# A change to a kernel

A Trainium2 kernel in Tile. Each change is traced through the code before it is run; then its result is given, and at the end why.

## The inputs

From the reference program:

~~~python
D_MODEL = 1024
BATCH = 1
SEQ = 512
DEPTH = 1
POOL_WINDOWS = (2, 4, 8, 16)
POOL_GROUPS = 4
POOL_W = D_MODEL // 2
POOL_GC = POOL_W // POOL_GROUPS
HEAD_DIM = 64
B_HEADS = 8
B_W = B_HEADS * HEAD_DIM
IDX_HEADS = 8
IDX_DIM = 32
DSA_TOPK = 256
C_HEADS = 8
C_KV_GROUPS = 2
C_W = C_HEADS * HEAD_DIM
KVW = C_KV_GROUPS * HEAD_DIM
CMP_LEN = 32
CMP_STRIDE = 16
SLC_LEN = 64
SLC_N = 16
WIN = 512
FORCE_BONUS = 1e4
N_BRANCH = 3
QBLK = 128
LN_EPS = 1e-5
NEG = -1e30
ALPHA = (2 * DEPTH) ** 0.25
BETA = (8 * DEPTH) ** -0.25
IN_WIDTHS = (POOL_W, POOL_W,
             B_W, HEAD_DIM, HEAD_DIM, B_W,
             IDX_HEADS * IDX_DIM, IDX_DIM, IDX_HEADS,
             C_W, KVW, KVW, KVW, KVW, KVW, KVW,
             C_HEADS * 3, C_W,
             N_BRANCH * D_MODEL)
N_IN = sum(IN_WIDTHS)
kernel_name = "hybrid_pool_dsa_nsa_deepnorm"
_drawn_inputs = setup_inputs
def setup_inputs(seed: int = 0) -> dict:
    key = jax.random.key(seed)
    ks = jax.random.split(key, 19)
    nrm = lambda k, shape, s: jax.random.normal(k, shape, jnp.float32) * s
    L, D = DEPTH, D_MODEL
    return {
        "x": nrm(ks[0], (BATCH, SEQ, D), 1.0),
        "w_in": nrm(ks[1], (L, D, N_IN), D ** -0.5),
        "b_in": nrm(ks[2], (L, N_IN), 0.02),
        "pool_w": nrm(ks[3], (L, POOL_GROUPS, POOL_GC, POOL_GC), POOL_GC ** -0.5),
        "pool_b": nrm(ks[4], (L, POOL_GROUPS, POOL_GC), 0.02),
        "pool_scale": 1.0 + nrm(ks[5], (L, POOL_W), 0.02),
        "cmp_pos_k": nrm(ks[6], (L, CMP_LEN, HEAD_DIM), 0.1),
        "cmp_pos_v": nrm(ks[7], (L, CMP_LEN, HEAD_DIM), 0.1),
        "cmp_w1_k": nrm(ks[8], (L, CMP_LEN * HEAD_DIM, HEAD_DIM), (CMP_LEN * HEAD_DIM) ** -0.5),
        "cmp_w2_k": nrm(ks[9], (L, HEAD_DIM, HEAD_DIM), HEAD_DIM ** -0.5),
        "cmp_w1_v": nrm(ks[10], (L, CMP_LEN * HEAD_DIM, HEAD_DIM), (CMP_LEN * HEAD_DIM) ** -0.5),
        "cmp_w2_v": nrm(ks[11], (L, HEAD_DIM, HEAD_DIM), HEAD_DIM ** -0.5),
        "w_proj_a": nrm(ks[12], (L, POOL_W, D), POOL_W ** -0.5 * BETA),
        "w_proj_b": nrm(ks[13], (L, B_W, D), B_W ** -0.5 * BETA),
        "w_proj_c": nrm(ks[14], (L, C_W, D), C_W ** -0.5 * BETA),
        "w_o": nrm(ks[15], (L, D, D), D ** -0.5 * BETA),
        "ln_g": 1.0 + nrm(ks[16], (L, D), 0.02),
        "ln_b": nrm(ks[17], (L, D), 0.02),
    }
def setup_inputs(seed=0):
    import zlib
    import numpy as np
    out = dict(_drawn_inputs(seed))
    spreads = {}
    factors = {'b_in': 8.0,
     'pool_b': 8.0,
     'pool_scale': 8.0,
     'cmp_pos_k': 8.0,
     'cmp_pos_v': 8.0,
     'cmp_w1_k': 8.0,
     'cmp_w2_k': 8.0,
     'cmp_w1_v': 4.354,
     'cmp_w2_v': 4.023,
     'w_proj_b': 3.043,
     'w_proj_c': 2.923,
     'ln_g': 2.86,
     'ln_b': 2.874}
    for name, (base, spread) in spreads.items():
        noise = np.random.default_rng([zlib.crc32(name.encode()), seed]).standard_normal(out[name].shape)
        drawn = base * np.exp(spread * noise) if base else spread * noise
        out[name] = __import__('jax').numpy.asarray(drawn.astype(out[name].dtype))
    for name, factor in factors.items():
        out[name] = (out[name] * factor).astype(out[name].dtype)
    return out
~~~

## The kernel

This version passes the check below.

~~~python
from contextlib import ExitStack
import concourse.bass as bass
import concourse.tile as tile
from concourse import mybir
from concourse._compat import with_exitstack
F32 = mybir.dt.float32
F32R = mybir.dt.float32r
BF = mybir.dt.bfloat16
F16 = mybir.dt.float16
AF = mybir.ActivationFunctionType
OP = mybir.AluOpType
AX = mybir.AxisListType
PSUM = bass.MemoryType.PSUM
S = 512
D = 1024
NT = S // 128
KT = D // 128
NEG = -1e30
MARK = -3e38
PSC = 2.0 ** 14
ALPHA = 2.0 ** 0.25
NV = 320
I_IQ, I_KK, I_CQ, I_KC, I_VC, I_CZ, I_BQ, I_BZ, I_AX, I_AZ, I_G = (
    1, 3, 5, 9, 10, 11, 15, 19, 23, 27, 31)
NTILES = I_G + 24
SMALL = (("posk", 32), ("posv", 32), ("pool_b", 4), ("pool_scale", 4), ("bmask", 4), ("rcnt", 16), ("rowv", 1),
         ("mcmp", 128), ("ident", 128))
EARLY = (0, I_KK)
@with_exitstack
def trunk(ctx, tc, a, out, dbg=None):
    nc = tc.nc
    dbg = dbg or (lambda *_: None)
    cp = ctx.enter_context(tc.tile_pool(name="cp", bufs=1))
    bp = ctx.enter_context(tc.tile_pool(name="bp", bufs=1))
    sp = ctx.enter_context(tc.tile_pool(name="sp", bufs=2))
    pd = ctx.enter_context(tc.tile_pool(name="pd", bufs=3, space=PSUM))
    pq = ctx.enter_context(tc.tile_pool(name="pq", bufs=4, space=PSUM))
    pv = ctx.enter_context(tc.tile_pool(name="pv", bufs=1, space=PSUM))
    BUFS = {"x": 8, "wst": 2, "wh": 3, "wl": 3, "s": 2, "p": 2, "pt": 2, "t": 16, "ks": 2, "b": 6}
    def big(tag, name, dt=F32, shape=(128, 2, 512)):
        return bp.tile(list(shape), dt, tag=tag, name=name, bufs=BUFS[tag])
    def sm(name, n=8, bufs=4):
        return sp.tile([128, n], F32, tag=name, name=name, bufs=bufs)
    def dps(name):
        return pd.tile([128, 512], F32, tag="pd", name=name)
    def qps(name):
        return pq.tile([128, 512], F32, tag="pq", name=name)
    def f(ap):
        return ap.bitcast(F32)
    def split(h, l, src):
        nc.scalar.activation(h, src, AF.Copy)
        nc.vector.tensor_sub(l, src, f(h))
    def mm3(ps, wh, wl, rh, rl, start, stop):
        nc.tensor.matmul(ps, wh, rh, start=start, stop=False)
        nc.tensor.matmul(ps, wh, rl, start=False, stop=False)
        nc.tensor.matmul(ps, wl, rh, start=False, stop=stop)
    def const(name):
        t = cp.tile(list(a[name].shape), F32, name=name)
        nc.sync.dma_start(t, a[name])
        return t
    small = {}
    def load_small():
        t, o = const("small"), 0
        for name, n in SMALL:
            small[name] = t[:, o:o + n]
            o += n
    POOL = [False]
    def load_w(src, n, tag="w"):
        st = big("wst", f"{tag}_st", F32, (128, 1024))[:, :n]
        h = big("wh", f"{tag}_h", F32R, (128, 1024))
        l = big("wl", f"{tag}_l", F32R, (128, 1024))
        with tc.high_priority():
            (nc.gpsimd if POOL[0] else nc.sync).dma_start(st, src)
            nc.scalar.activation(h[:, :n], st, AF.Copy)
            eng = nc.gpsimd if POOL[0] else nc.vector
            eng.tensor_sub(l[:, :n], st, f(h[:, :n]))
        return h, l
    idle = big("b", "idle", BF, (128, 512))
    nc.vector.memset(idle, 0.0)
    ps = qps("idle")
    for _ in range(8):
        nc.tensor.matmul(ps, idle[:, :128], idle, start=True, stop=True)
    xh = [big("x", f"xh{i}", F32R) for i in range(4)]
    xl = [big("x", f"xl{i}", F32R) for i in range(4)]
    early = {}
    xst = [big("pt", f"xst{i}", F32, (128, 4, 512)) for i in range(2)]
    def load_x(k):
        st = xst[k // 4][:, k % 4]
        dma = nc.sync.dma_start(st, a["xT"][:, k, :])
        split(xh[k // 2][:, k % 2, :], xl[k // 2][:, k % 2, :], st)
        return dma
    def load_early(i, c, n):
        if i not in early:
            early[i] = [big(t, f"w{i}{c}", d, (128, 1024)) for t, c, d in (
                ("s", "s", F32), ("t", "h", F32R), ("t", "l", F32R))]
        s = slice(c * 1024 // n, (c + 1) * 1024 // n)
        st, h, l = early[i]
        nc.sync.dma_start(st[:, s], a["wt"][i][:, s])
        split(h[:, s], l[:, s], st[:, s])
    bias = const("bias")
    with tc.high_priority():
        for k in "a01b23c4d567":
            if k in "abcd":
                load_early(EARLY["abcd".index(k) % 2], "abcd".index(k) // 2, 2)
            else:
                dma = load_x(int(k))
    ctx.enter_context(tc.issue_after(dma.ins))
    def X(part, k, s0=0, s1=S):
        return (xh, xl)[part][k // 2][:, k % 2, s0:s1]
    bhalf = cp.tile([128, NTILES], F32, name="bhalf")
    nc.vector.tensor_scalar(bhalf, bias, 0.5, None, op0=OP.mult)
    def dense(i, s0=0, ps=None):
        wh, wl = early[i][1:] if i in early else load_w(a["wt"][i], 1024, f"w{i}")
        ps = (ps or dps)(f"d{i}")
        n = S - s0
        for k in range(KT):
            w = slice(k * 128, k * 128 + 128)
            mm3(ps[:, :n], wh[:, w], wl[:, w], X(0, k, s0), X(1, k, s0), k == 0, k == KT - 1)
            yield
        return ps[:, :n], bias[:, i:i + 1]
    def hi(dst, src, b):
        nc.scalar.activation(dst, src, AF.Identity, bias=b)
    def lo(dst, src, b, h):
        nc.vector.scalar_tensor_tensor(dst, src, b, f(h), op0=OP.add, op1=OP.subtract)
    LOW, UPP = slice(0, 64), slice(64, 128)
    def keystack(name, ps, b, r, kk=None):
        o = LOW if r == UPP else UPP
        kk = big("t", name, F32R) if kk is None else kk
        with tc.high_priority():
            hi(kk[r, 0], ps[r], b[r])
            lo(kk[r, 1], ps[r], b[r], kk[r, 0])
        nc.gpsimd.tensor_copy(kk[o], f(kk[r]))
        return kk
    KS = {}
    def keypair(g):
        ps, b = yield from dense(I_KK + g, ps=dps if g else qps)
        KS[g] = big("ks", f"ks{g}", F32R, (128, 2, 544))
        keystack(f"ks{g}", ps, b, LOW, KS[g][:, :, 32:])
        return KS[g], keystack(f"kw{g}", ps, b, UPP)
    def queries(i, name):
        ps, b = yield from dense(i)
        q = big("t", name, F32R)
        with tc.high_priority():
            for hh, r in enumerate((LOW, UPP)):
                hi(q[r, hh], ps[r], b[r])
            for hh, r, o in ((0, LOW, UPP), (1, UPP, LOW)):
                lo(q[o, hh], ps[r], b[r], q[r, hh])
        return q
    VH = cp.tile([128, NT, 320], F16, name="vh")
    VL = cp.tile([128, NT, 320], F16, name="vl")
    IW = cp.tile([128, NT, 8], F32, name="iw")
    GS = cp.tile([128, NT, 24], F32, name="gs")
    vscale = cp.tile([128, 1], F32, name="vscale")
    yscale = cp.tile([128, 1], F32, name="yscale")
    WV = []
    def values_load():
        for c in range(4):
            st = big("ppss"[c], f"wvst{c}", F32, (128, 2, NV))
            h = big("t", f"wvh{c}", F32R, (128, 2, NV))
            l = big("t", f"wvl{c}", F32R, (128, 2, NV))
            with tc.high_priority():
                nc.sync.dma_start(st, a["wve"][:, 2 * c:2 * c + 2, :])
                split(h, l, st)
            WV.append((h, l))
        return
        yield
    def values():
        bve = big("b", "bve", F32, (128, NV))
        nc.sync.dma_start(bve, bass.AP(tensor=a["bve"].tensor, offset=a["bve"].offset, ap=[[0, 128], [1, NV]]))
        vv = [big("s", f"v32{i}", F32, (128, 2, NV)) for i in range(2)]
        mx = sm("vmx", NT, 1)
        for ts in ((0, 1, 2), (3,)):
            ps = {t: qps(f"ve{t}")[:, :NV] for t in ts}
            for k in range(KT):
                for t in ts:
                    mm3(ps[t], X(0, k, t * 128, t * 128 + 128), X(1, k, t * 128, t * 128 + 128),
                        WV[k // 2][0][:, k % 2, :], WV[k // 2][1][:, k % 2, :], k == 0, k == KT - 1)
                    yield
            for t in ts:
                v = vv[t // 2][:, t % 2]
                nc.vector.tensor_add(v, ps[t], bve)
                nc.vector.tensor_reduce(mx[:, t:t + 1], v, AX.X, OP.max, apply_absolute_value=True)
        VS.extend((vv, mx))
    VS = []
    def vscales():
        vv, mx = VS
        nc.vector.tensor_reduce(mx[:, :1], mx, AX.X, OP.max)
        vm = qps("vmt")[:, :128]
        nc.tensor.transpose(vm, mx[:, :1].to_broadcast([128, 128]), small["ident"])
        e2 = sm("ve2", 1, 1)
        nc.vector.tensor_reduce(e2, vm, AX.X, OP.max)
        nc.vector.tensor_scalar(e2, e2, 2.0 ** -100, None, op0=OP.max)
        eb = sp.tile([128, 1], mybir.dt.uint32, name="eb", bufs=1)
        nc.vector.tensor_scalar(eb, e2.bitcast(mybir.dt.uint32), 0x7F800000, None, op0=OP.bitwise_and)
        nc.vector.reciprocal(vscale, eb.bitcast(F32))
        nc.vector.tensor_scalar(vscale, vscale, 2.0 ** 13, None, op0=OP.mult)
        nc.vector.tensor_scalar(yscale, eb.bitcast(F32), 2.0 ** -14 / PSC, None, op0=OP.mult)
        for i in range(2):
            t, v = slice(2 * i, 2 * i + 2), vv[i]
            nc.scalar.activation(VH[:, t], v, AF.Copy, scale=vscale)
            nc.vector.scalar_tensor_tensor(VL[:, t], v, vscale, VH[:, t], op0=OP.mult, op1=OP.subtract)
        yield
    KI = cp.tile([128, 512], F32R, name="ki")
    QI, KB, negm = [], [], {}
    def dsa_keys():
        ps, b = yield from dense(0, ps=qps)
        hi(KI[64:96], ps[64:96], b[64:96])
        lo(KI[96:128], ps[64:96], b[64:96], KI[64:96])
        nc.gpsimd.tensor_copy(KI[0:64], f(KI[64:128]))
        gw = big("b", "gw", F32, (128, 512))
        hi(gw[96:128], ps[96:128], b[96:128])
        KB.append(keystack("kb", ps, b, LOW))
        gt = cp.tile([128, NT, 32], F32, name="gt")
        gw = gw.rearrange("p (j q r) -> p q j r", j=NT, q=4)
        for q in range(4):
            nc.vector.transpose(gt[32 * q:32 * q + 32], gw[96:128, q])
        nc.vector.tensor_scalar(IW, gt[:, :, :8], 8 ** -0.5 * 32 ** -0.5, None, op0=OP.mult)
        nc.scalar.activation(GS, gt[:, :, 8:], AF.Tanh, scale=0.5)
        nc.vector.tensor_scalar(GS, GS, 1.0, PSC * 0.5, op0=OP.add, op1=OP.mult)
    def index_queries(i):
        ps, b = yield from dense(I_IQ + i, s0=128, ps=dps if i else qps)
        for hh in range(4):
            if hh % 2 == 0:
                q2 = big("t", f"qi{i}{hh}", F32R)
            q = q2[:, hh % 2, :384]
            r = [slice(32 * (hh ^ z), 32 * (hh ^ z) + 32) for z in range(4)]
            l, o = (r[2], r[3]) if hh % 2 == 0 else (r[3], r[2])
            nc.gpsimd.memset(f(q[o]), 0.0)
            hi(q[r[0]], ps[r[0]], b[r[0]])
            lo(q[l], ps[r[0]], b[r[0]], q[r[0]])
            nc.scalar.activation(q[r[1]], f(q[r[0]]), AF.Copy)
            QI.append(q)
    def index_scores(j):
        n = (j + 1) * 128
        acc = cp.tile([128, n], F32, name=f"acc{j}")
        for h in range(8):
            ps = qps(f"is{j}{h}")[:, :n]
            nc.tensor.matmul(ps, QI[h][:, (j - 1) * 128:j * 128], KI[:, :n], start=True, stop=True)
            rel = big("b", "rel", F32, (128, 512))[:, :n]
            nc.scalar.activation(rel, ps, AF.Relu)
            if h == 0:
                nc.vector.tensor_scalar(acc, rel, IW[:, j, 0:1], None, op0=OP.mult)
            else:
                nc.vector.scalar_tensor_tensor(acc, rel, IW[:, j, h:h + 1], acc, op0=OP.mult, op1=OP.add)
            yield
        dg = acc[:, j * 128:n]
        nc.vector.tensor_add(dg, dg, cmask[:, 384:512])
        dbg(f"score{j}", acc)
        negm[j] = acc
    def topk_round(j):
        m8 = sm("m8", 8, 6)
        nc.vector.max(m8, negm[j])
        nc.vector.match_replace(negm[j], m8, negm[j], MARK)
    def topk_end(j):
        nc.vector.tensor_scalar(negm[j], negm[j], MARK, NEG, op0=OP.not_equal, op1=OP.mult)
        dbg(f"negm{j}", negm[j])
    KCH = cp.tile([128, 2, 32], F32R, name="kch")
    KCL = cp.tile([128, 2, 32], F32R, name="kcl")
    VC = [cp.tile([128, 2, 4, 64], BF, name=f"vc{p}") for p in range(3)]
    CP = {}
    def compress_in(i, nm):
        pos = small["pos" + nm]
        w1s = big("s", "w1s", F32, (128, 16, 64))
        w1h = big("t", "w1h", F32R, (128, 16, 64))
        w1l = big("t", "w1l", F32R, (128, 16, 64))
        nc.sync.dma_start(w1s, a["w1" + nm])
        split(w1h, w1l, w1s)
        ps, b = yield from dense(i)
        bk = big("s", "bk", F32, (128, 2, 31, 16))
        for g in range(2):
            r = (LOW, UPP)[g]
            for hf in range(2):
                nc.vector.scalar_tensor_tensor(
                    bk[64 * hf:64 * hf + 64, g],
                    ps[r, 16 * hf:16 * hf + 496].rearrange("p (n l) -> p n l", l=16), b[r],
                    pos[r, None, 16 * hf:16 * hf + 16].to_broadcast([64, 31, 16]),
                    op0=OP.add, op1=OP.add)
        bh = big("t", "bkh", F32R, (128, 62, 16))
        bl = big("t", "bkl", F32R, (128, 62, 16))
        split(bh, bl, bk.rearrange("p g n l -> p (g n) l"))
        CP[nm] = w1h, w1l, bh, bl
    def compress_w2(nm, m):
        w2s = big("b", "w2s", F32, (64, m))
        w2h, w2l = (cp.tile([64, m], F32R, name=n + nm) for n in ("w2h", "w2l"))
        nc.sync.dma_start(w2s, a["w2" + nm])
        split(w2h, w2l, w2s)
        return w2h, w2l
    def compress_mid(nm):
        w1h, w1l, bh, bl = CP[nm]
        ps = dps("cp" + nm)[:64, :62]
        for l in range(16):
            mm3(ps, w1h[:, l, :], w1l[:, l, :], bh[:, :, l], bl[:, :, l], l == 0, l == 15)
            if l % 4 == 3:
                yield
        th = sp.tile([64, 62], F32, name="th", bufs=1)
        nc.scalar.activation(th, ps, AF.Tanh, scale=0.5)
        z = big("b", "hz", F32, (64, 2, 4, 32))
        nc.vector.memset(z, 0.0)
        for g in range(2):
            c = slice(31 * g, 31 * g + 31)
            nc.vector.scalar_tensor_tensor(z[:, g, :, :31], th[:, None, c].to_broadcast([64, 4, 31]), 1.0,
                                           ps[:, None, c].to_broadcast([64, 4, 31]), op0=OP.add, op1=OP.mult)
        zh = big("b", "hth", F32R, (64, 2, 4, 32))
        zl = big("b", "htl", F32R, (64, 2, 4, 32))
        split(zh, zl, z)
        CP[nm] = zh, zl
    def compress_k():
        HH, HL, w2h, w2l = CP["k"] + W2[0]
        ps = dps("kc")[:, :64].rearrange("p (g n) -> p g n", g=2)
        mm3(ps, w2h, w2l, HH[:, :, 0, :], HL[:, :, 0, :], True, True)
        nc.scalar.activation(KCH, ps, AF.Copy, scale=0.5)
        nc.vector.scalar_tensor_tensor(KCL, ps, 0.5, f(KCH), op0=OP.mult, op1=OP.subtract)
        compressed_keys(0)
        yield
    def compressed_keys(g):
        for z, k in enumerate((KCH, KCL)):
            nc.gpsimd.tensor_copy(KS[g][:, z, :32], f(k[:, g]))
    def compress_v():
        HH, HL, w2h, w2l = CP["v"] + W2[1]
        bmask = small["bmask"]
        v32 = sp.tile([128, 2, 64], F32, name="vc32", bufs=1)
        ps = dps("vc")[:, :128].rearrange("p (g d) -> p g d", g=2)
        for g in range(2):
            mm3(ps[:, g], HH[:, g].rearrange("p r n -> p (r n)"), HL[:, g].rearrange("p r n -> p (r n)"),
                w2h, w2l, True, True)
        nc.vector.tensor_scalar(v32, ps, vscale, 0.5, op0=OP.mult, op1=OP.mult)
        for p in range(3):
            v1 = sp.tile([128, 2, 64], BF, name="vc1", bufs=2)
            nc.vector.tensor_copy(v1, v32)
            if p < 2:
                nc.vector.tensor_sub(v32, v32, v1)
            for g in range(2):
                nc.vector.tensor_mul(VC[p][:, g], v1[:, g, None, :].to_broadcast([128, 4, 64]),
                                     bmask[:, :, None].to_broadcast([128, 4, 64]))
        yield
    def silu2(i, dst):
        ps, b = yield from dense(i)
        z = big("b", "z", F32, (128, 512))
        with tc.high_priority():
            nc.scalar.activation(dst, ps, AF.Tanh, scale=0.5, bias=bhalf[:, i:i + 1])
            hi(z, ps, b)
        nc.vector.scalar_tensor_tensor(dst, dst, 1.0, z, op0=OP.add, op1=OP.mult)
    class Unit:
        def __init__(self, nm, acc, j, Q, K, mask, vs, gate, cmp=None):
            self.nm, self.acc, self.j, self.Q, self.K = nm, acc, j, Q, K
            self.mask, self.vs, self.gate, self.cmp = mask, vs, gate, cmp
            self.nsub = 1 if j < (1 if cmp else 2) else 2
            self.pt = None
        def front(self, u):
            nm, j, Q, K, gate = self.nm, self.j, self.Q, self.K, self.gate
            n, nk = (j + 1) * 128, j + 1
            nsub = self.nsub
            nh = 4 // nsub
            nb, den = sm("nb", 4), sm("den", 4)
            cmp = self.cmp
            if cmp and u == 0:
                cmp.begin(j, Q, K)
            c, w = (0, slice(0, n)) if not cmp else (32, slice(0, n + 32)) if j < NT - 1 else (0, slice(32, n + 32))
            hb, m = nh // 2, c + n
            sc = []
            for b in range(2):
                ps = qps("qk" + nm)
                for i in range(b * hb, b * hb + hb):
                    e = u * nh + i
                    q = Q[e // 2][:, e % 2, j * 128:(j + 1) * 128]
                    o = (i % hb) * m
                    sc.append(ps[:, o + c:o + m])
                    for z in range(2):
                        nc.tensor.matmul(ps[:, o:o + m], q, K[:, z, w], start=z == 0, stop=z == 1)
                for i in range(b * hb, b * hb + hb):
                    nc.vector.tensor_tensor_reduce(sc[i], sc[i], self.mask, -0.125, 3e38, OP.add, OP.min,
                                                   nb[:, i:i + 1])
                    if c:
                        cmp.score(u * nh + i, ps[:, (i % hb) * m:(i % hb) * m + 32])
                for i in range(b * hb, b * hb + hb):
                    nc.scalar.activation(sc[i], sc[i], AF.Exp, scale=-1.0, bias=nb[:, i:i + 1],
                                         accum_out=den[:, i:i + 1])
                yield
            r = sm("r", 4)
            nc.vector.reciprocal(r[:, :nh], den[:, :nh])
            if gate is None:
                nc.vector.tensor_scalar(r[:, :nh], r[:, :nh], PSC, None, op0=OP.mult)
            else:
                nc.vector.tensor_mul(r[:, :nh], r[:, :nh], gate[:, u * nh:(u + 1) * nh])
            p = big("p", "p" + nm, F16, (128, 2, nh, n))
            for b in range(2):
                for i in range(b * hb, b * hb + hb):
                    nc.scalar.activation(p[:, 0, i], sc[i], AF.Copy, scale=r[:, i:i + 1])
                for i in range(b * hb, b * hb + hb):
                    self.last = nc.vector.scalar_tensor_tensor(p[:, 1, i], sc[i], r[:, i:i + 1], p[:, 0, i],
                                                               op0=OP.mult, op1=OP.subtract)
            if cmp and u == nsub - 1:
                cmp.probs()
            m = 2 * nh * nk
            if u == 0:
                self.pt = big("pt", "pt" + nm, F16, (128, nsub * m, 128))
            nc.sync.dma_start_transpose(self.pt[:, u * m:(u + 1) * m, :], p.rearrange("p z i n -> p (z i n)"))
        def back(self, first):
            if self.nsub == 1:
                pw = self.pt.rearrange("p (z s i k) t -> p z i k s t", z=2, s=2, i=2)
            else:
                pw = self.pt.rearrange("p (s z i k) t -> p z i k s t", s=2, z=2, i=2)
            for k in range(self.j + 1):
                for z, v in ((0, VH), (0, VL), (1, VH)):
                    for i in range(2):
                        nc.tensor.matmul(self.acc[64 * i:64 * i + 64], v[:, k, self.vs * 64:self.vs * 64 + 64],
                                         pw[:, z, i, k], start=first, stop=False, skip_group_check=True)
                    first = False
                yield
    class Compressed:
        def __init__(self, g):
            self.g = g
        def begin(self, j, Q, K):
            self.j = j
            self.s = sp.tile([128, 4, 32], F32, name="cs", bufs=1)
            self.mx = sm("cmx", 4, 2)
            self.scale = 0.125 if j == NT - 1 else -1.0
            if j == NT - 1:
                ps = dps("sc")[:, :128].rearrange("p (h n) -> p h n", h=4)
                for h in range(4):
                    q = Q[h // 2][:, h % 2, j * 128:(j + 1) * 128]
                    for z in range(2):
                        nc.tensor.matmul(ps[:, h], q, K[:, z, :32], start=z == 0, stop=z == 1)
                nc.vector.tensor_add(self.s, ps, mcmp[:, j, None].to_broadcast([128, 4, 32]))
                nc.vector.tensor_reduce(self.mx[:, :4], self.s, AX.X, OP.max)
        def score(self, h, ps):
            nc.vector.tensor_tensor_reduce(self.s[:, h], ps, mcmp[:, self.j], -0.125, 3e38, OP.add, OP.min,
                                           self.mx[:, h:h + 1])
        def probs(self):
            g, j, s = self.g, self.j, self.s
            den, r = sm("cden", 4, 2), sm("cr", 4, 2)
            nc.vector.tensor_sub(s, s, self.mx[:, :4, None].to_broadcast([128, 4, 32]))
            nc.scalar.activation(s, s, AF.Exp, scale=self.scale)
            nc.vector.tensor_reduce(den, s, AX.X, OP.add)
            nc.vector.reciprocal(r, den)
            nc.vector.tensor_mul(r, r, GS[:, j, 12 * g:12 * g + 12:3])
            if j == 0:
                nc.vector.tensor_scalar(r, r, rowv, None, op0=OP.mult)
            nc.vector.tensor_mul(s, s, r[:, :, None].to_broadcast([128, 4, 32]))
            p = sp.tile([128, 2, 4, 32], F16, name="cp", bufs=1)
            nc.scalar.activation(p[:, 0], s, AF.Copy)
            nc.vector.tensor_sub(p[:, 1], s, p[:, 0])
            self.pt = sp.tile([128, 2, 128], F16, name="cpt", bufs=2)
            nc.sync.dma_start_transpose(self.pt, p.rearrange("p z h n -> p (z h n)"))
        def back(self, acc):
            g, pt = self.g, self.pt
            for e in range(2):
                for z, p in ((0, 0), (0, 1), (0, 2), (1, 0), (1, 1)):
                    nc.tensor.matmul(acc[:, e], VC[p][:, g, 2 * e:2 * e + 2].rearrange("p a d -> p (a d)"), pt[:, z],
                                     start=False, stop=False, skip_group_check=True)
    def finish(acc, j, Z, y):
        c = slice(j * 128, j * 128 + 128)
        nc.vector.scalar_tensor_tensor(y[:, :, c], acc, yscale, Z[:, :, c], op0=OP.mult, op1=OP.mult)
    ACC = pv.tile([128, 2, 2, 128], F32, name="acc2")
    turn = [0]
    def psum_acc():
        turn[0] ^= 1
        return ACC[:, turn[0]]
    YA = []
    PL = {}
    def pool_setup():
        plw = big("b", "plw", F32, (128, 4, 128))
        nc.sync.dma_start(plw, a["pool_w"])
        pl = big("t", "plhl", F32R, (128, 2, 4, 128))
        split(pl[:, 0], pl[:, 1], plw)
        PL["w"] = pl
        PL.update(small)
    def pool_x(g):
        w = 2 << g
        ps, b = yield from dense(I_AX + g)
        x0 = big("b", "x0", F32, (128, 512))
        with tc.high_priority():
            hi(x0, ps, b)
        cur = x0
        for i in range(g + 1):
            nxt = big("b", "xs", F32, (128, 512))
            sft = 1 << i
            nc.gpsimd.tensor_add(nxt[:, sft:], cur[:, sft:], cur[:, :S - sft])
            nc.gpsimd.tensor_copy(nxt[:, :sft], cur[:, :sft])
            cur = nxt
        e = sm("pe", 16, 1)
        nc.vector.tensor_mul(e[:, :w - 1], cur[:, :w - 1], PL["rcnt"][:, :w - 1])
        nc.vector.tensor_sub(e[:, :w - 1], e[:, :w - 1], x0[:, :w - 1])
        nc.vector.scalar_tensor_tensor(x0, cur, 1.0 / w, x0, op0=OP.mult, op1=OP.subtract)
        nc.vector.tensor_copy(x0[:, :w - 1], e[:, :w - 1])
        ph = PL["x", g] = big("t", "ph", F32R)
        split(ph[:, 0], ph[:, 1], x0)
    def pool_z(g):
        z = PL["z", g] = big("b", "za", F32, (128, 512))
        yield from silu2(I_AZ + g, z)
        nc.gpsimd.tensor_scalar(z, z, PL["pool_scale"][:, g:g + 1], 0.5, op0=OP.mult, op1=OP.mult)
    def pool_y(g):
        z = PL["z", g]
        ph = PL["x", g]
        ps = dps("pool")
        mm3(ps, PL["w"][:, 0, g], PL["w"][:, 1, g], ph[:, 0], ph[:, 1], True, True)
        yield
        nc.vector.scalar_tensor_tensor(z, ps, PL["pool_b"][:, g:g + 1], z, op0=OP.add, op1=OP.mult)
        if g % 2 == 0:
            YA.append((big("t", f"yah{g}", F32R), big("t", f"yal{g}", F32R)))
        split(YA[g // 2][0][:, g % 2], YA[g // 2][1][:, g % 2], z)
        dbg(f"ya{g}", z)
    M32 = []
    def gate_d(d, br, t=None):
        i = I_G + 3 * d + br
        ps, b = yield from dense(i)
        t = big("b", "tg", F32, (128, 512)) if t is None else t
        with tc.high_priority():
            nc.scalar.activation(t, ps, AF.Tanh, scale=0.5, bias=bhalf[:, i:i + 1])
        return t
    def branch_d(d, br, Y, t, dst):
        wh, wl = load_w(a["wp"][br, d], 512, f"wp{br}")
        ps = dps("pp")
        for e in range(4):
            w = slice(e * 128, e * 128 + 128)
            yh, yl = Y[e // 2]
            mm3(ps, wh[:, w], wl[:, w], yh[:, e % 2], yl[:, e % 2], e == 0, e == 3)
            yield
        with tc.high_priority():
            nc.vector.scalar_tensor_tensor(dst, t, 1.0, ps, op0=OP.add, op1=OP.mult)
    tg, YS, MH, ML = {}, {}, [], []
    def merge_g(br, d):
        tg[br, d] = yield from gate_d(d, br)
    EG = {}
    def early_g(br, d):
        if d % 2 == 0:
            EG[br] = big("s", f"eg{br}{d}", F32)
        tg[br, d] = yield from gate_d(d, br, EG[br][:, d % 2])
    def merge(br, d):
        if d + 1 < KT and (br, d + 1) not in tg:
            yield from merge_g(br, d + 1)
        t = tg[br, d]
        if br == 0:
            if d % 2 == 0:
                M32.append(big("t", f"m{d}"))
            yield from branch_d(d, 0, YA, t, M32[d // 2][:, d % 2])
        else:
            yield from branch_d(d, br, YS[br], t, t)
            m = M32[d // 2][:, d % 2]
            nc.gpsimd.tensor_add(m, m, t)
            if br == 1:
                if d == 0:
                    MH.extend(big("pt", f"mh{i}", F32R, (128, 4, 512)) for i in range(2))
                    ML.extend(big(t, f"ml{i}", F32R) for i, t in enumerate("sspp"))
                split(MH[d // 4][:, d % 4], ML[d // 2][:, d % 2], m)
                dbg(f"m{d}", m)
    def split_y(br, src):
        YS[br] = []
        for g in range(2):
            h, l = big("t", f"yh{br}{g}", F32R), big("t", f"yl{br}{g}", F32R)
            split(h, l, src[g])
            YS[br].append((h, l))
    kk, qc, qb, zc, zb = {}, {}, {}, {}, {}
    YC, YB = [], []
    def gate(d, g, i, e, name):
        if e == 0:
            d[g] = big("t", name)
        yield from silu2(i, d[g][:, e])
    def f_kk(g):
        kk[g] = yield from keypair(g)
        if g:
            compressed_keys(g)
    def f_qc(g, e):
        q = yield from queries(I_CQ + 2 * g + e, f"cq{g}{e}")
        qc.setdefault(g, []).append(q)
    def f_qb(g, e):
        q = yield from queries(I_BQ + 2 * g + e, f"bq{g}{e}")
        qb.setdefault(g, []).append(q)
    def f_zc(g, e):
        yield from gate(zc, g, I_CZ + 2 * g + e, e, f"zc{g}")
    def f_zb(g, e):
        yield from gate(zb, g, I_BZ + 2 * g + e, e, f"zb{g}")
    def f_pool():
        pool_setup()
        return
        yield
    flags = set()
    class Stream:
        def __init__(self, items):
            self.items, self.cur, self.credit, self.done = list(items), None, 0.0, set()
        def step(self, n=1.0):
            self.credit += n
            while self.credit >= 1:
                if self.cur is None:
                    while self.items and isinstance(self.items[0], str) and self.items[0] in flags:
                        self.items.pop(0)
                    if not self.items or isinstance(self.items[0], str):
                        self.credit = 0
                        return False
                    self.key = self.items.pop(0)
                    self.cur = self.key[0](*self.key[1:])
                try:
                    next(self.cur)
                    self.credit -= 1
                except StopIteration:
                    self.cur = None
                    self.done.add((self.key[0].__name__, *(z for z in self.key[1:] if isinstance(z, int))))
            return True
        def until(self, *keys):
            while any(k not in self.done for k in keys):
                assert self.step(1.0), keys
        def rest(self):
            while self.step(1.0):
                pass
    cmask = const("cmask")
    ctx.enter_context(tc.manual_schedule(engines={mybir.EngineType.PE}))
    load_small()
    W2 = [compress_w2("k", 128), compress_w2("v", 64)]
    st = Stream([(dsa_keys,)])
    st2 = Stream([(f_kk, 0)])
    for n in (2, 1, 1, 1, 1, 1, 2):
        for _ in range(n):
            st.step()
        for _ in range(n):
            st2.step()
    Stream([(index_queries, 0), (f_qc, 0, 0), (values_load,), (index_queries, 1), (f_qc, 0, 1), (values,)]).rest()
    mcmp, rowv = small["mcmp"].rearrange("p (j n) -> p j n", j=NT), small["rowv"]
    POOL[0] = True
    F = Stream([(compress_in, I_KC, "k"), (vscales,), (compress_in, I_VC, "v"), (f_zc, 0, 0), (compress_mid, "k"),
                (f_zc, 0, 1), (compress_k,), (compress_mid, "v"), (f_qc, 1, 0), (f_qc, 1, 1), (compress_v,),
                (early_g, 0, 0), (f_kk, 1), (early_g, 0, 1), (f_pool,), (f_zc, 1, 0), (pool_x, 0), (early_g, 0, 2),
                (pool_z, 0), (pool_x, 1), (early_g, 0, 3), (pool_y, 0), (pool_z, 1), (f_zc, 1, 1), (pool_x, 2), (pool_y, 1),
                (pool_z, 2), (pool_x, 3), (pool_y, 2), (pool_z, 3), (pool_y, 3),
                "c0", (f_qb, 0, 0), (f_qb, 0, 1)] + [(merge, 0, d) for d in range(3)] + [(f_zb, 0, 0), (f_zb, 0, 1)] +
               [(merge, 0, d) for d in range(3, 7)] + [(early_g, 2, 0), (merge, 0, 7)] +
               [(early_g, 2, d) for d in range(1, 4)] +
               ["c1", (f_qb, 1, 0), (f_qb, 1, 1), (f_zb, 1, 0), (f_zb, 1, 1)] + [(merge, 2, d) for d in range(KT)])
    ix = Stream([(index_scores, j) for j in (1, 2, 3)])
    while ix.step():
        F.step(2)
    rounds = [(topk_round, j) for _ in range(16) for j in (1, 2)] + [(topk_end, 1), (topk_end, 2)]
    rounds += [(topk_round, 3)] * 16 + [(topk_end, 3)]
    tkn = [0.0]
    def tk(n):
        tkn[0] += n
        while rounds and tkn[0] >= 1:
            tkn[0] -= 1
            fn, j = rounds.pop(0)
            fn(j)
    def tk_until(j):
        while (topk_end, j) in rounds:
            fn, i = rounds.pop(0)
            fn(i)
    work = []
    for g in range(2):
        for j in (3, 2, 1, 0):
            for br in range(2):
                work.append(("c", g, j, br))
    for g in range(2):
        for j in range(NT):
            work.append(("b", g, j, 0))
    LAG = 2
    backs = []
    accs, cmps = {}, {}
    nsub = 0
    def flush(limit):
        while backs and backs[0][0] <= limit:
            _, un, w = backs.pop(0)
            if limit == 1000:
                F.step(8)
            kind, g, j, br = w
            if kind == "c":
                F.until(("vscales",), ("compress_v",), ("f_zc", g, 0), ("f_zc", g, 1))
            for _ in un.back(br == 0):
                F.step(0.3)
            if kind == "b":
                F.until(("f_zb", g, 0), ("f_zb", g, 1))
                finish(un.acc, j, zb[g], YB[g])
            elif br == 1:
                cmps[g, j].back(un.acc)
                finish(un.acc, j, zc[g], YC[g])
                if j == 0:
                    flags.add(f"c{g}")
                    if g == 1:
                        split_y(2, YC)
    for w in work:
        kind, g, j, br = w
        if kind == "c":
            if br == 0:
                accs[w[:3]] = psum_acc()
            F.until(("compress_k",), *([("f_kk", g)] if g else []), *([("f_qc", g, e) for e in range(2)] if g else []))
            if j == 3 and br == 0:
                YC.append(big("t", f"yc{g}"))
            gv = GS[:, j, :].rearrange("p (h b) -> p h b", b=3)
            if br == 0:
                cmps[g, j] = Compressed(g)
            un = Unit(f"c{g}{j}{br}", accs[w[:3]], j, qc[g], kk[g][br], cmask[:, (3 - j) * 128:],
                      1 + 2 * br + g, gv[:, 4 * g:4 * g + 4, 1 + br], None if br else cmps[g, j])
        else:
            F.until(("f_qb", g, 0), ("f_qb", g, 1))
            if j == 0:
                YB.append(big("t", f"yb{g}"))
            if j:
                tk_until(j)
            un = Unit(f"b{g}{j}", psum_acc(), j, qb[g], KB[0], cmask[:, 384:] if j == 0 else negm[j],
                      0, None)
        for u in range(un.nsub):
            for _ in un.front(u):
                F.step(3.25)
            with tc.issue_after(un.last.ins):
                tk(1.7)
            nsub += 1
            F.step(2)
            flush(nsub - LAG)
        backs.append((nsub, un, w))
    flush(1000)
    F.rest()
    POOL[0] = False
    split_y(1, YB)
    WO = [[], []]
    def load_wo(hf, c, tag):
        h, l = big(tag, f"woh{hf}{c}", F32R), big(tag, f"wol{hf}{c}", F32R)
        st = big("wst", "wo_st", F32)
        nc.sync.dma_start(st, a["wo"][hf, c])
        split(h, l, st)
        WO[hf].append((h, l))
        return
        yield
    R = [(merge_g, 1, 0)]
    for d in range(KT):
        R.append((merge, 1, d))
        if d < 4:
            R.append((load_wo, 0, d, "t"))
    Stream(R).rest()
    lng, lnb = big("t", "lng", F32, (128, 1024)), big("t", "lnb", F32, (128, 1024))
    for t_, nme in ((lng, "ln_g"), (lnb, "ln_b")):
        nc.sync.dma_start(t_, bass.AP(tensor=a[nme].tensor, offset=a[nme].offset, ap=[[0, 128], [1, D]]))
    nc.gpsimd.tensor_scalar(lng, lng, -0.5, 1.0, op0=OP.mult, op1=OP.mult)
    Zt = [big(t, f"z{i}", F32, (128, 1024)) for i, t in enumerate("tttt")]
    for t in range(NT):
        nc.sync.dma_start(Zt[t], a["x"][t * 128:(t + 1) * 128, :])
        nc.gpsimd.tensor_scalar(Zt[t], Zt[t], ALPHA, 1.0, op0=OP.mult, op1=OP.mult)
    for c in range(4):
        for _ in load_wo(1, c, "x"):
            pass
    def wo_mm(ps, hf, t, k0, k1, c0=0, c1=512):
        c = slice(t * 128, (t + 1) * 128)
        for k in range(k0, k1):
            wh, wl = WO[hf][k // 2]
            mm3(ps[:, :c1 - c0], MH[k // 4][:, k % 4, c], ML[k // 2][:, k % 2, c], wh[:, k % 2, c0:c1],
                wl[:, k % 2, c0:c1], k == 0, k == KT - 1)
    def add_x(t, ps, c0, c1):
        z = Zt[t][:, c0:c1]
        nc.vector.scalar_tensor_tensor(z, ps[:, :c1 - c0], 0.5, z, op0=OP.mult, op1=OP.add)
    def stats(t, c0, c1):
        nc.vector.bn_stats(bst[t][:, c0 // 256 * 6:c0 // 256 * 6 + 6], Zt[t][:, c0:c1])
    bst = [sm("bst", 24) for _ in range(NT)]
    pss = [dps("wo"), dps("wo")]
    for k0, k1 in ((0, KT - 1), (KT - 1, KT)):
        for t in range(2):
            wo_mm(pss[t], 0, t, k0, k1)
    for t in range(NT):
        if t > 1:
            pss.append(dps("wo"))
            wo_mm(pss[t], 0, t, 0, KT)
        add_x(t, pss[t], 0, 512)
        for c in (0, 256):
            stats(t, c, c + 256)
    for t in range(NT):
        last = t == NT - 1
        for c0, c1 in ((512, 768), (768, 1024)) if last else ((512, 1024),):
            ps = dps("wo")
            wo_mm(ps, 1, t, 0, KT, c0 - 512, c1 - 512)
            add_x(t, ps, c0, c1)
            for c in range(c0, c1, 256):
                stats(t, c, c + 256)
        z = Zt[t]
        mv, ve, y, e = sm("mv", 2), sm("ve", 1), sm("rs", 1), sm("nw", 1)
        nc.vector.bn_aggr(mv, bst[t])
        nc.vector.tensor_scalar(ve, mv[:, 1:2], 1e-5, None, op0=OP.add)
        nc.scalar.activation(y, ve, AF.Sqrt)
        nc.vector.reciprocal(y, y)
        nc.vector.scalar_tensor_tensor(e, y, ve, y, op0=OP.mult, op1=OP.mult)
        nc.vector.scalar_tensor_tensor(y, e, 3.0, y, op0=OP.subtract, op1=OP.mult)
        cut = (0, 512, 1024) if last else (0, 384, 768, 1024)
        cs = [slice(c0, c1) for c0, c1 in zip(cut, cut[1:])]
        if not last:
            c = cs.pop()
            nc.gpsimd.tensor_scalar(z[:, c], z[:, c], mv[:, 0:1], y, op0=OP.subtract, op1=OP.mult)
            nc.gpsimd.tensor_mul(z[:, c], z[:, c], lng[:, c])
            nc.gpsimd.tensor_add(z[:, c], z[:, c], lnb[:, c])
            nc.sync.dma_start(out[t * 128:(t + 1) * 128, c], z[:, c])
        for c in cs:
            nc.vector.scalar_tensor_tensor(z[:, c], z[:, c], mv[:, 0:1], lng[:, c], op0=OP.subtract, op1=OP.mult)
        for c in cs:
            nc.vector.scalar_tensor_tensor(z[:, c], z[:, c], y, lnb[:, c], op0=OP.mult, op1=OP.add)
            nc.sync.dma_start(out[t * 128:(t + 1) * 128, c], z[:, c])
def layout(v):
    import numpy as np
    v = {k: np.asarray(x) for k, x in v.items()}
    x, w, b = v["x"][0], v["w_in"][0], v["b_in"][0]
    names = ["a_x", "a_z", "b_q", "b_k", "b_v", "b_z", "i_q", "i_k", "i_w", "c_q", "c_kc", "c_vc", "c_ks",
             "c_vs", "c_kw", "c_vw", "c_g", "c_z", "g"]
    widths = [512, 512, 512, 64, 64, 512, 256, 32, 8, 512, 128, 128, 128, 128, 128, 128, 24, 512, 3072]
    col, o = {}, 0
    for n, wd in zip(names, widths):
        col[n] = np.arange(o, o + wd)
        o += wd
    tiles = [np.concatenate([col[n] for n in ("b_k", "i_k", "i_w", "c_g")])]
    tiles += np.split(col["i_q"], 2)
    for g in range(2):
        tiles.append(np.concatenate([col[n][64 * g:64 * g + 64] for n in ("c_ks", "c_kw")]))
    for n in ("c_q", "c_kc", "c_vc", "c_z", "b_q", "b_z", "a_x", "a_z"):
        tiles += np.split(col[n], len(col[n]) // 128)
    for d in range(8):
        tiles += [col["g"][1024 * br + 128 * d:1024 * br + 128 * d + 128] for br in range(3)]
    ix = np.stack(tiles)
    vi = np.concatenate([col[n] for n in ("b_v", "c_vs", "c_vw")])
    c = np.ascontiguousarray
    r = {
        "x": x,
        "xT": c(x.T.reshape(8, 128, S).transpose(1, 0, 2)),
        "wt": c(w.reshape(8, 128, -1)[:, :, ix].transpose(2, 1, 0, 3).reshape(NTILES, 128, 1024)),
        "bias": c(b[ix].T),
        "wve": c(w[:, vi].reshape(8, 128, NV).transpose(1, 0, 2)),
        "bve": c(b[vi]),
        "wp": c(np.stack([v[n][0] for n in ("w_proj_a", "w_proj_b", "w_proj_c")])
                .reshape(3, 4, 128, 8, 128).transpose(0, 3, 2, 1, 4).reshape(3, 8, 128, 512)),
        "wo": c(v["w_o"][0].reshape(4, 2, 128, 2, 512).transpose(3, 0, 2, 1, 4).reshape(2, 4, 128, 1024)),
        "pool_w": c(v["pool_w"][0].transpose(1, 0, 2)),
        "pool_b": c(v["pool_b"][0].T),
        "pool_scale": c(v["pool_scale"][0].reshape(4, 128).T),
        "ln_g": v["ln_g"][0], "ln_b": v["ln_b"][0],
    }
    for n in "kv":
        p = v["cmp_pos_" + n][0].T
        r["pos" + n] = c(np.concatenate([p, p]))
        r["w1" + n] = c(v["cmp_w1_" + n][0].reshape(2, 16, 64, 64).transpose(0, 2, 1, 3).reshape(128, 16, 64))
    r["w2k"] = c(np.concatenate([v["cmp_w2_k"][0]] * 2, 1))
    r["w2v"] = c(v["cmp_w2_v"][0])
    f4 = np.float32
    t = np.arange(128)
    r["cmask"] = np.concatenate([np.zeros((128, 384), f4), np.where(t[None] <= t[:, None], 0, NEG).astype(f4)], 1)
    r["ident"] = np.eye(128, dtype=f4)
    n = np.arange(32)
    tt = (np.arange(4)[None, :] * 128 + t[:, None])[:, :, None]
    r["mcmp"] = np.where((16 * n + 31 <= tt) & (n < 31), 0, NEG).astype(f4)
    r["rowv"] = (t >= 31).astype(f4)[:, None]
    r["bmask"] = (t[:, None] // 32 == np.arange(4)[None]).astype(f4)
    r["rcnt"] = c(np.broadcast_to((1.0 / np.arange(1, 17)).astype(f4), (128, 16)))
    r["small"] = np.concatenate([r.pop(k).reshape(128, n) for k, n in SMALL], 1)
    return {k: c(x) for k, x in r.items()}
def kernel(**inputs):
    import concourse.bacc as _bacc
    from concourse.bass_utils import run_bass_kernel_spmd as _run
    nc = _bacc.Bacc("TRN2", target_bir_lowering=False, num_devices=1)
    arrays, args = {}, {}
    for name, v in layout(inputs).items():
        arrays[f"in_{name}_dram"] = v
        args[name] = nc.dram_tensor(f"in_{name}_dram", v.shape, mybir.dt.from_np(v.dtype), kind="ExternalInput").ap()
    out = nc.dram_tensor("out_0_dram", (S, D), F32, kind="ExternalOutput").ap()
    with tile.TileContext(nc, schedule_with_timeline_sim=True) as tc:
        trunk(tc, args, out)
    r = _run(nc, [arrays], core_ids=[0])
    return r.results[0]["out_0_dram"].reshape(1, S, D)
~~~

## The check

Each version is built for the chip and then run in the instruction-level simulator with its race detector on. The run must end, and the outputs must be finite and agree with the reference within bounds. A version can fail by a data race, a semaphore race, a deadlock, NaN or inf, wrong values, a read of memory that it has not written, or a refusal by the build. The simulator fills memory that was never written with NaN and refuses most reads of bytes that still belong to an earlier tile. Tile gives a tile its slot at its first write; tiles of one tag take their slots in the order in which the code first writes them, while other ready work may be reordered; a deadlock over slots is found when the kernel is built. The race detector takes semaphore waits and drains, with what follows from them, as order. Queue order serves between TensorE's matmuls and transposes, except in the row-tile case below; on another engine it does not order a compute instruction's write after an earlier compute instruction's read, whatever the distance. It also counts as data races, when nothing orders them, two engines on one PSUM bank and 32-partition quadrant, reads included; two matmuls from different row tiles of one tiling mode into one bank and quadrant; and two Pool instructions in which different Q7 cores both read or both write the same 16 partitions, the cores being counted from each operand's start partition. A wait on an engine's compute instruction covers its earlier compute instructions. Most reads of SBUF or PSUM bytes last written under another tensor's name are refused, padding included.

## Change 1, to the kernel above

~~~diff
--- before.py
+++ after.py
@@ -616,12 +616,12 @@
     Stream([(index_queries, 0), (f_qc, 0, 0), (values_load,), (index_queries, 1), (f_qc, 0, 1), (values,)]).rest()
     mcmp, rowv = small["mcmp"].rearrange("p (j n) -> p j n", j=NT), small["rowv"]
     POOL[0] = True
-    F = Stream([(compress_in, I_KC, "k"), (vscales,), (compress_in, I_VC, "v"), (f_zc, 0, 0), (compress_mid, "k"),
-                (f_zc, 0, 1), (compress_k,), (compress_mid, "v"), (f_qc, 1, 0), (f_qc, 1, 1), (compress_v,),
+    F = Stream([(compress_in, I_KC, "k"), (vscales,), (compress_in, I_VC, "v"), (f_zc, 0, 0), (f_zc, 0, 1),
+                (compress_mid, "k"), (f_qc, 1, 0), (compress_k,), (compress_mid, "v"), (f_qc, 1, 1), (compress_v,),
                 (early_g, 0, 0), (f_kk, 1), (early_g, 0, 1), (f_pool,), (f_zc, 1, 0), (pool_x, 0), (early_g, 0, 2),
-                (pool_z, 0), (pool_x, 1), (early_g, 0, 3), (pool_y, 0), (pool_z, 1), (f_zc, 1, 1), (pool_x, 2), (pool_y, 1),
-                (pool_z, 2), (pool_x, 3), (pool_y, 2), (pool_z, 3), (pool_y, 3),
-                "c0", (f_qb, 0, 0), (f_qb, 0, 1)] + [(merge, 0, d) for d in range(3)] + [(f_zb, 0, 0), (f_zb, 0, 1)] +
+                (pool_z, 0), (pool_x, 1), (early_g, 0, 3), (pool_y, 0), (pool_z, 1), (pool_x, 2), (pool_y, 1),
+                (pool_z, 2), (pool_x, 3), (f_zc, 1, 1), (pool_z, 3), (pool_y, 2),
+                "c0", (f_qb, 0, 0), (pool_y, 3), (f_qb, 0, 1)] + [(merge, 0, d) for d in range(3)] + [(f_zb, 0, 0), (f_zb, 0, 1)] +
                [(merge, 0, d) for d in range(3, 7)] + [(early_g, 2, 0), (merge, 0, 7)] +
                [(early_g, 2, d) for d in range(1, 4)] +
                ["c1", (f_qb, 1, 0), (f_qb, 1, 1), (f_zb, 1, 0), (f_zb, 1, 1)] + [(merge, 2, d) for d in range(KT)])
@@ -654,25 +654,29 @@
     accs, cmps = {}, {}
     nsub = 0
     def flush(limit):
-        while backs and backs[0][0] <= limit:
-            _, un, w = backs.pop(0)
+        while backs and (limit == 1000 or len(backs) > 1 and backs[1][0] <= limit):
+            pair, n = backs[:2], 0
+            del backs[:2]
             if limit == 1000:
-                F.step(8)
-            kind, g, j, br = w
-            if kind == "c":
-                F.until(("vscales",), ("compress_v",), ("f_zc", g, 0), ("f_zc", g, 1))
-            for _ in un.back(br == 0):
-                F.step(0.3)
-            if kind == "b":
-                F.until(("f_zb", g, 0), ("f_zb", g, 1))
-                finish(un.acc, j, zb[g], YB[g])
-            elif br == 1:
-                cmps[g, j].back(un.acc)
-                finish(un.acc, j, zc[g], YC[g])
-                if j == 0:
-                    flags.add(f"c{g}")
-                    if g == 1:
-                        split_y(2, YC)
+                F.step(12)
+            for _, un, (kind, g, j, br) in pair:
+                if kind == "c":
+                    F.until(("vscales",), ("compress_v",), ("f_zc", g, 0), ("f_zc", g, 1))
+                else:
+                    F.until(("f_zb", g, 0), ("f_zb", g, 1))
+            for _, un, (kind, g, j, br) in pair:
+                for _ in un.back(br == 0):
+                    n += 1
+                if kind == "b":
+                    finish(un.acc, j, zb[g], YB[g])
+                elif br == 1:
+                    cmps[g, j].back(un.acc)
+                    finish(un.acc, j, zc[g], YC[g])
+                    if j == 0:
+                        flags.add(f"c{g}")
+                        if g == 1:
+                            split_y(2, YC)
+            F.step(0.3 * n)
     for w in work:
         kind, g, j, br = w
         if kind == "c":
~~~

### Trace

1. The diff, hunk by hunk.
- Hunk 1 reorders `F`. `(f_zc,0,1)` moves before `compress_mid k`, and `(f_qc,1,0)` before `compress_k`. `(f_zc,1,1)` moves after `pool_x 3`, `pool_z 3` goes before `pool_y 2`, and `pool_y 3` goes behind `"c0"` and `(f_qb,0,0)`. It touches tags `t` (16 slots), `b` (6), `wst/wh/wl`, and `pd` (3 banks).
- Hunk 2 makes `flush` pop two units at once, keyed on `backs[1][0]`. The `until` calls come first, both backs follow without `F.step` between them, and `F.step(0.3 * n)` comes last. It touches tag `pt` (2 slots), tag `p`, the bank of `ACC`, and the `YC`/`YB` writes.

2. Lifetime of `pt`. `front` allocates `self.pt = big("pt", ...)` at `u == 0`. Its first write is the `dma_start_transpose` at the end of that sub-front. The readers are the matmuls of `back`. `BUFS` gives `"pt": 2`. TensorE is under `tc.manual_schedule(engines={PE})`, read here as PE keeping the traced order. A third `pt` write therefore waits for matmuls of an older back.

3. Sub-front counts. `nsub = 1 if j < (1 if cmp else 2) else 2`. For g=0 the units in order are A=c030 (2), B=c031 (2), C=c020 (2), D=c021 (2), E=c010 (2, has cmp), F'=c011 (1), G=c000 (1), H=c001 (1). `backs.append((nsub, un, w))` gives keys A=2, B=4, C=6, D=8, E=10, F'=11, G=12, H=13. After each sub-front the code calls `flush(nsub - 2)`, before the current unit is appended.

4. Old order, as a yardstick. Back A is traced at nsub=4, after B's second sub-front and before C's first. Back B is traced at nsub=6, after both fronts of C. C's `pt` is then written with A's back already traced, so two tiles are live, B and C. Later, at nsub=11, flush(9) pops D, after F' front. F'.pt needs D's slot, and D's back follows directly on PE without needing F'.pt. The old code thus tolerates a back traced after the third tile's write, so that pattern alone is no fault.

5. New order. The pair (A,B) needs `backs[1][0] = 4 <= limit`, so nsub=6.
- At nsub=4, limit is 2 and `backs` holds only A.
- At nsub=5, after C u=0, limit is 3 and nothing pops.
- At nsub=6, after C u=1, both backs are traced.

C.pt is first written at the end of C u=0. It needs A's slot, which frees only after back A, and back A stands on PE behind C's u=1 score matmuls and the `F` steps traced between.

6. Does PE work before back A depend on the blocked transpose? The transpose of C u=0 is `nc.sync.dma_start_transpose(self.pt[...], p...)` and reads `p` (tag `p`, 2 slots). C u=0 holds one `p` slot until back A. C u=1 takes the other, freed after B u=1's transpose into B.pt, which already has its slot. C u=1's score matmuls need `pq` banks. With 4 banks and two per sub-front, C u=0's banks are freed when `p` is written, which does not need `pt`. This chain does not close a cycle.

7. Sync queue. Since `POOL[0] = True`, `load_w` issues on `nc.gpsimd`, so `dense` weights do not pass through SP. The SP DMAs in `F` are `w1s` in `compress_in` (early) and `plw` in `pool_setup`. Those are other ready work, which Tile may order ahead of a blocked transpose. SP is not in the manual set.

8. `cpt` has 2 slots. `cmp.probs` of A writes one and C's `probs` at u=1 writes the other. A's `cmps.back` is traced in the same flush. E's `probs` at nsub=10 needs A's slot, long since free. `cp` and `cs` have one slot each and do not wait on `pt`.

9. Next pairs.
- (C,D) needs limit 8, so nsub=10. D.pt is written at nsub=7 into B's slot, freed at nsub=6. E.pt at nsub=9 waits for back C, traced at 10. This repeats step 6.
- (E,F') needs limit 11, so nsub=13. F'.pt at 11 takes D's slot. G.pt at 12 needs E's slot and H.pt at 13 needs F' slot. Both backs are traced after H's front. G and H each hold one `p` slot until then. G's `p` needs E u=1's slot and H's needs F' slot, and both of those transposes have their `pt`. Two blocked `p` tiles fit in two slots. G's `cpt` needs C's slot, which is free.
- (G,H) needs limit 13, so nsub=15. The next unit c130 has sub-fronts 14 and 15. Its `p` tiles need the transposes of G and H, which complete after backs E and F'. Its `pt` waits on back G, traced at 15 behind its u=1 score matmuls and the `F` steps traced between.
- In the b units, b00=27 and b01=28. The pair (25,26) pops at 28 and (27,28) at 30, with b02 at 29 and 30, the same shape. b03 at 31,32 takes the freed slot. (b02=30, b03=32) pops at 34, during b11, with b10 at 33 and b11 at 34 both blocked, as G and H were.

The `pt` and `p` rings close without a cycle.

10. `ACC` bank. `psum_acc` alternates the two halves of one bank. A c pair shares one acc. The first back starts at k=0 with `start=True` for both i (partitions 0-63 and 64-127), and then everything accumulates through `cmps.back` and `finish`. The Trainium skill, page "PSUM — Partial Sum Buffer", states that a first matmul clears the written bits of the whole bank on its quadrants, not the data. In a b pair, `finish` of the first is traced before the second back starts, so no two groups are open. Tile orders the DVE read against the PE write on that bank.

11. Python-level order. `pool_y 2` reads `PL["z",2]` and `PL["x",2]`, both made earlier. `pool_y 3` uses `YA[1]`, created by `pool_y 2`, and precedes `merge 0`. `compress_k` follows `compress_mid k`. `until(f_zc,1,1)` lies before `"c0"`. `"c0"` is set at nsub=15, before b units ask for `f_qb 0`. `"c1"` is set at 28 and b10 asks for `f_qb 1` at 33. `until(f_zb,0,*)` at 30 is reachable.

12. Tag `b`, 6 slots.
- At `compress_mid v`, z, zh and zl follow the k pair, which `compress_k` has read by then.
- At `pool_x 3`, za2 is live, plus x0 and two xs, giving 4.
- `pool_z 3` holds za2, za3 and z.

All fit.

13. Tag `t`, 16 slots. Around `(f_qb,0,0)` the live tiles are KB, kw1, qc1 ×2, zc0 (until finish H), yc0, yc1, zc1, plhl, ph3, YA ×4 and qb00, which makes 15. qc0 ×2 and kw0 end with H's front at 13. `pool_y 3` frees ph3 and plhl before qb01, giving 14, then m0 and m2 reach 16. zc0 is freed at the flush that sets `"c0"`, so zb0 fits. Before `"c0"`, if `F` reaches `pool_y 2` while g=0 fronts remain, the list is KB, kw0, qc0 ×2, qc1 ×2, kw1, zc0, zc1, yc0, plhl, YA0 ×2, ph3 and YA1 ×2, which is 16, since ph2 is read before YA1 is written. Pacing decides this. About 8.5 credits plus 0.3n per sub-front over 13 sub-fronts gives roughly 120, plus 48 from the `ix` loop. `pool_y 2` sits after about 21 dense items of 8, plus 13 more yields, near 180. It is reached close to nsub 13-15, when kw0 and qc0 are dying. The old order had the same peak, so the margin is thin but plausible. The late peak (m4, m6, zb, yb, yh/yl) now frees zc1 and qc1 by nsub=28.

14. Weighing. No data hazard was found, since every moved read has its writer traced earlier. The remaining risk is a slot deadlock at build, on `t` in step 13 or on the deeper `pt` wait. The riskiest new access is C's transpose into `pt` one sub-front before back A. It is closed since the PE work traced before back A does not need C's `pt`. The forecast is a pass, with deadlock as the main alternative.

Verdict before the run: it passes the check (chance of passing: 57 in 100).

### Result

The version deadlocked.

~~~text
DeadlockException: Deadlock detected!
Tile zc0_708 (needed by I-761, InstActivation from kernel.py::340) is waiting for a slot of tag 't' of pool 'bp' (bufs=16); all of that tag's slots are held by bkh_621, bkh_704, bkl_622, bkl_705, cq00_326, cq01_435, kb_223, kw0_242, qi00_277, qi02_286, qi10_386, qi12_395, w1h_560, w1h_641, w1l_561, w1l_642.
Tile is31_834 (needed by I-835, InstMatmult from kernel.py::238) is waiting for a slot of tag 'pq' of pool 'pq' (bufs=4); all of that tag's slots are held by is25_774, is26_785, is27_796, is30_809.
Tile w4_h_1198 (needed by I-1201, InstActivation from kernel.py::74) is waiting for a slot of tag 'wh' of pool 'bp' (bufs=3); all of that tag's slots are held by w31_h_1131, w7_h_891, w8_h_1041.
Tile w13_st_1331 (needed by I-1334, InstDMACopy from kernel.py::73) is waiting for a slot of tag 'wst' of pool 'bp' (bufs=2); all of that tag's slots are held by w34_st_1266, w4_st_1197.
If the tiles on a line above must be live at the same time, raise bufs= for their tag or give some of them another tag.
  line 856, in kernel: with tile.TileContext(nc, schedule_with_timeline_sim=True) as tc:
~~~

## Trying a fix

The message shows `zc0_708` waiting for `t`, and `is31_834` for `pq`, whose four banks `is25`, `is26`, `is27` and `is30` hold. The two `compress_in` calls, four `qi`, two `cq`, `kb` and `kw0` fill `t`. `compress_mid` "k" would free four. `F` takes two yields per index step: `zc0` is due at yield 26, just before `is25`. With `(f_zc, 0, 1)` moved forward, `compress_mid` takes yields 34 to 37, and the last two trace behind `is31` on the ordered TensorE. The pending relus likely stand behind the blocked `zc0` work, perhaps through `z` in tag `b`, so no bank frees. The `wh` and `wst` waits follow. A repair can trace `compress_mid` before the banks run out. Restoring it before `(f_zc, 0, 1)` gives yields 26 to 29, ahead of `is27`; no extra space is needed.

~~~diff
--- before.py
+++ after.py
@@ -617,6 +617,6 @@
     mcmp, rowv = small["mcmp"].rearrange("p (j n) -> p j n", j=NT), small["rowv"]
     POOL[0] = True
-    F = Stream([(compress_in, I_KC, "k"), (vscales,), (compress_in, I_VC, "v"), (f_zc, 0, 0), (f_zc, 0, 1),
-                (compress_mid, "k"), (f_qc, 1, 0), (compress_k,), (compress_mid, "v"), (f_qc, 1, 1), (compress_v,),
+    F = Stream([(compress_in, I_KC, "k"), (vscales,), (compress_in, I_VC, "v"), (f_zc, 0, 0), (compress_mid, "k"),
+                (f_zc, 0, 1), (f_qc, 1, 0), (compress_k,), (compress_mid, "v"), (f_qc, 1, 1), (compress_v,),
                 (early_g, 0, 0), (f_kk, 1), (early_g, 0, 1), (f_pool,), (f_zc, 1, 0), (pool_x, 0), (early_g, 0, 2),
                 (pool_z, 0), (pool_x, 1), (early_g, 0, 3), (pool_y, 0), (pool_z, 1), (pool_x, 2), (pool_y, 1),
~~~

Only `is25` and `is26` can wait in `pq` before `compress_mid` "k" ends and frees four `t` slots, as in the passing order. `zc0` and the first `f_qc` tile then bring `t` to at most 14 of 16. The paired `flush` and the later `F` moves remain. Recounting `pt`, `p` and `cpt` finds no cycle, though `t` is full before `m4` until the last g=1 fronts end, as before. A pass is more likely than a hidden second deadlock. Chance of passing: 73 in 100.

The patched version passed the check.

The run confirms that the restored order breaks the cycle; it does not show how the relus were held, and the patched version was not run on a chip. The cause says "the last two trace behind `is31`". It is three: yield 34 precedes `is31`, and 35 to 37 follow it. The patch cures the fault for the check. It gives up only the move of `(f_zc, 0, 1)` ahead of `compress_mid` "k".

## Why change 1 failed

A tile waiting for a slot is safe only if the instructions that free a slot can run without that tile. Here they are TensorE matmuls, which `manual_schedule` keeps in traced order, so, with the relus that free the banks held, they must come before the index scores run out of banks. The rule comes from `BUFS`, the four banks of `pq`, the PE order and the message. The passing kernel has the same seventeenth tile in `t`, but its `compress_mid` "k" ends while banks are still free.

On a chip. The build stops while the instructions are being ordered, so no program exists and nothing reaches a chip.

The trace in hindsight. No step visited the start of `F` with the `ix` loop. Step 1 noted "`(f_zc,0,1)` moves before `compress_mid k`", but step 11 checked only that "`compress_k` follows `compress_mid k`". Step 13 counted `t` only around `pool_y 2` and later, and used the loop merely as "48 from the `ix` loop". Listing the `big("t", ...)` tiles live at `(f_zc, 0, 0)` gives 16 before `zc0`. Counting yields against the `qps` tiles of `index_scores` then puts releasing matmuls behind the fifth bank request.

Step 4 is false in "at nsub=11, flush(9) pops D". D has key 8 and pops at nsub=10. The pattern meant there occurs at nsub=12, where G's `pt` needs E's slot.

The deeper `pt` wait and the late order around `pool_y 2`, the other risks named, remain in the patched version, which passed the check, so neither caused this result.

To carry over. When stream items are reordered under a fixed TensorE order, count each tag's live tiles at every moved item, the earliest included. Where a tile must wait for a slot, check that the releasing matmuls come before an interleaved stream runs out of PSUM banks, unless the reads that free those banks can run without the waiting tile.
